# Activation-table ordering around the gate computations, and a rescheduled w_ada stream that borrows value slots

A Trainium2 kernel in Tile, reviewed for correctness before it was run.

## The reference

~~~python
import jax, jax.numpy as jnp
from jax import lax
import numpy as np
D_MODEL = 1024
BATCH = 1
SEQ = 128
DEPTH = 1
DEC_BATCH = 1
DEC_SEQ = 1024
PAST_LEN = 128
GRID_W = 64
GLA_HEADS = 4
GLA_DK = D_MODEL // 16
GLA_DV = D_MODEL // 8
GLA_LOWRANK = 16
GLA_GATE_NORM = 16.0
HGRN_HEADS = 4
HGRN_EXPAND = D_MODEL // 8
HGRN_DV = D_MODEL // 8
GLA_KW = GLA_HEADS * GLA_DK
GLA_VW = GLA_HEADS * GLA_DV
HGRN_KW = HGRN_HEADS * HGRN_EXPAND
HGRN_VW = HGRN_HEADS * HGRN_DV
IN_SIZES = (GLA_KW, GLA_KW, GLA_VW, GLA_VW, 2 * GLA_LOWRANK, HGRN_KW, 2 * HGRN_KW, HGRN_VW, HGRN_VW)
IN_WIDTH = GLA_KW * 2 + GLA_VW * 2 + 2 * GLA_LOWRANK + HGRN_KW * 3 + HGRN_VW * 2
FFN_HIDDEN = ((8 * D_MODEL // 3 + 127) // 128) * 128
CONV_W = 3
CHUNK = 16
EPS = 1e-6
kernel_name = 'hybrid_gla_hgrn2_diffusion_step'
def rmsnorm(x, g):
    xf = x.astype(jnp.float32)
    y = xf * lax.rsqrt(jnp.mean(xf * xf, axis=-1, keepdims=True) + EPS)
    return (y * g.astype(jnp.float32)).astype(x.dtype)
def chunk_gated_linear(q, k, v, log_f, s0):
    B, H, T, DK = q.shape
    DV = v.shape[-1]
    N = T // CHUNK
    f32 = jnp.float32
    q = q.astype(f32).reshape(B, H, N, CHUNK, DK)
    k = k.astype(f32).reshape(B, H, N, CHUNK, DK)
    v = v.astype(f32).reshape(B, H, N, CHUNK, DV)
    b = jnp.cumsum(log_f.astype(f32).reshape(B, H, N, CHUNK, DK), axis=3)
    b_last = b[:, :, :, -1:, :]
    lower = jnp.tril(jnp.ones((CHUNK, CHUNK), dtype=bool))[:, :, None]
    rel = b[:, :, :, :, None, :] - b[:, :, :, None, :, :]
    decay = jnp.exp(jnp.where(lower, rel, -jnp.inf))
    scores = jnp.einsum('bhnid,bhnijd,bhnjd->bhnij', q, decay, k)
    o_intra = jnp.einsum('bhnij,bhnjv->bhniv', scores, v)
    q_in = q * jnp.exp(b)
    k_out = k * jnp.exp(b_last - b)
    f_chunk = jnp.exp(b_last[:, :, :, 0, :])
    def step(S, xs):
        qc, kc, vc, fc = xs
        o = jnp.einsum('bhcd,bhdv->bhcv', qc, S)
        S = fc[..., None] * S + jnp.einsum('bhcd,bhcv->bhdv', kc, vc)
        return S, o
    xs = (jnp.moveaxis(q_in, 2, 0), jnp.moveaxis(k_out, 2, 0), jnp.moveaxis(v, 2, 0), jnp.moveaxis(f_chunk, 2, 0))
    s_final, o_inter = lax.scan(step, s0.astype(f32), xs)
    o = o_intra + jnp.moveaxis(o_inter, 0, 2)
    return o.reshape(B, H, T, DV), s_final
def bidir_scan(q, k_fwd, k_bwd, v, logf_fwd, logf_bwd, s0_fwd, s0_bwd):
    flip = lambda t: jnp.flip(t, axis=2)
    o_f, s_f = chunk_gated_linear(q, k_fwd, v, logf_fwd, s0_fwd)
    o_b, s_b = chunk_gated_linear(flip(q), flip(k_bwd), flip(v), flip(logf_bwd), s0_bwd)
    return o_f + flip(o_b), s_f, s_b
def to_heads(t, n):
    B, T, W = t.shape
    return t.reshape(B, T, n, W // n).transpose(0, 2, 1, 3)
def hybrid_mixer(h, s_gla, s_hgrn, w_in, w_gla_up, b_gla, lb, gla_norm, hgrn_norm, w_out):
    B, T, _ = h.shape
    offsets = np.cumsum(IN_SIZES)[:-1].tolist()
    q_a, k_a, v_a, g_a, lr_a, q_b, f_b, i_b, g_b = jnp.split(h @ w_in, offsets, axis=-1)
    lr = lr_a.reshape(B, T, 2, GLA_LOWRANK)
    alpha_logit = jnp.einsum('btdr,drk->dbtk', lr, w_gla_up) + b_gla[:, None, None, :]
    log_alpha = jax.nn.log_sigmoid(alpha_logit.astype(jnp.float32)) / GLA_GATE_NORM
    qa = to_heads(q_a, GLA_HEADS) * (GLA_DK ** -0.5)
    ka = to_heads(k_a, GLA_HEADS)
    va = to_heads(v_a, GLA_HEADS)
    o_a, sa_f, sa_b = bidir_scan(qa, ka, ka, va, to_heads(log_alpha[0], GLA_HEADS), to_heads(log_alpha[1], GLA_HEADS), s_gla[:, 0], s_gla[:, 1])
    o_a = rmsnorm(o_a.transpose(0, 2, 1, 3).astype(h.dtype), gla_norm) * jax.nn.silu(g_a).reshape(B, T, GLA_HEADS, GLA_DV)
    f_raw = f_b.reshape(B, T, 2, HGRN_KW).astype(jnp.float32)
    log_f = jnp.logaddexp(jnp.log(lb), jnp.log1p(-lb) + jax.nn.log_sigmoid(f_raw))
    i_gate = -jnp.expm1(log_f)
    qb = to_heads(q_b, HGRN_HEADS)
    vb = to_heads(i_b, HGRN_HEADS)
    o_h, sb_f, sb_b = bidir_scan(qb, to_heads(i_gate[:, :, 0], HGRN_HEADS), to_heads(i_gate[:, :, 1], HGRN_HEADS), vb, to_heads(log_f[:, :, 0], HGRN_HEADS), to_heads(log_f[:, :, 1], HGRN_HEADS), s_hgrn[:, 0], s_hgrn[:, 1])
    o_h = rmsnorm(o_h.transpose(0, 2, 1, 3).astype(h.dtype), hgrn_norm) * jax.nn.silu(g_b).reshape(B, T, HGRN_HEADS, HGRN_DV)
    merged = jnp.concatenate([o_a.reshape(B, T, GLA_VW), o_h.reshape(B, T, HGRN_VW)], axis=-1)
    new_gla = jnp.stack([sa_f, sa_b], axis=1).astype(s_gla.dtype)
    new_hgrn = jnp.stack([sb_f, sb_b], axis=1).astype(s_hgrn.dtype)
    return merged @ w_out, new_gla, new_hgrn
def dw_conv(u, conv_w, conv_b, grid):
    B, T, C = u.shape
    if grid:
        rows = T // GRID_W
        img = u.reshape(B, rows, GRID_W, C)
        out = lax.conv_general_dilated(img, conv_w[:, :, None, :], (1, 1), 'SAME', dimension_numbers=('NHWC', 'HWIO', 'NHWC'), feature_group_count=C)
        out = out.reshape(B, T, C)
    else:
        out = lax.conv_general_dilated(u, conv_w[CONV_W // 2][:, None, :], (1,), 'SAME', dimension_numbers=('NWC', 'WIO', 'NWC'), feature_group_count=C)
    return out + conv_b
def conv_ffn(h, w_up, conv_w, conv_b, w_down, grid):
    u = dw_conv(h @ w_up, conv_w, conv_b, grid)
    gate, up = jnp.split(u, 2, axis=-1)
    return (jax.nn.silu(gate) * up) @ w_down
def trunk_layer(x, mod, s_gla, s_hgrn, norm1, norm2, w_in, w_gla_up, b_gla, lb, gla_norm, hgrn_norm, w_out, w_ffn_up, ffn_conv, b_ffn_conv, w_ffn_down, grid):
    shift1, scale1, gate1, shift2, scale2, gate2 = jnp.split(mod, 6, axis=-1)
    h = rmsnorm(x, norm1) * (1 + scale1) + shift1
    mix, new_gla, new_hgrn = hybrid_mixer(h, s_gla, s_hgrn, w_in, w_gla_up, b_gla, lb, gla_norm, hgrn_norm, w_out)
    x = x + gate1 * mix
    h = rmsnorm(x, norm2) * (1 + scale2) + shift2
    x = x + gate2 * conv_ffn(h, w_ffn_up, ffn_conv, b_ffn_conv, w_ffn_down, grid)
    return x, new_gla, new_hgrn
def setup_inputs(seed: int = 0) -> dict:
    key = jax.random.key(seed)
    ks = jax.random.split(key, 24)
    n = lambda i, shape: jax.random.normal(ks[i], shape, jnp.float32)
    return {
        'x_prompt': n(0, (BATCH, SEQ, D_MODEL)),
        'x_sample': n(1, (DEC_BATCH, DEC_SEQ, D_MODEL)),
        'state_gla': 0.5 * n(2, (DEC_BATCH, DEPTH, 2, GLA_HEADS, GLA_DK, GLA_DV)),
        'state_hgrn': 0.5 * n(3, (DEC_BATCH, DEPTH, 2, HGRN_HEADS, HGRN_EXPAND, HGRN_DV)),
        'c': n(4, (DEC_BATCH, D_MODEL)),
        'c_ctx': n(5, (D_MODEL,)),
        'w_ada': 0.5 * D_MODEL ** -0.5 * n(6, (DEPTH, D_MODEL, 6 * D_MODEL)),
        'b_ada': 0.02 * n(7, (DEPTH, 6 * D_MODEL)),
        'norm1': 1.0 + 0.02 * n(8, (DEPTH, D_MODEL)),
        'norm2': 1.0 + 0.02 * n(9, (DEPTH, D_MODEL)),
        'w_in': D_MODEL ** -0.5 * n(10, (DEPTH, D_MODEL, IN_WIDTH)),
        'w_gla_up': GLA_LOWRANK ** -0.5 * n(11, (DEPTH, 2, GLA_LOWRANK, GLA_KW)),
        'b_gla': 0.1 * n(12, (DEPTH, 2, GLA_KW)),
        'hgrn_lb': 0.5 * n(13, (DEPTH + 1, 2, HGRN_KW)),
        'gla_norm': 1.0 + 0.02 * n(14, (DEPTH, GLA_DV)),
        'hgrn_norm': 1.0 + 0.02 * n(15, (DEPTH, HGRN_DV)),
        'w_out': D_MODEL ** -0.5 * n(16, (DEPTH, D_MODEL, D_MODEL)),
        'w_ffn_up': D_MODEL ** -0.5 * n(17, (DEPTH, D_MODEL, 2 * FFN_HIDDEN)),
        'ffn_conv': (CONV_W * CONV_W) ** -0.5 * n(18, (DEPTH, CONV_W, CONV_W, 2 * FFN_HIDDEN)),
        'b_ffn_conv': 0.02 * n(19, (DEPTH, 2 * FFN_HIDDEN)),
        'w_ffn_down': FFN_HIDDEN ** -0.5 * n(20, (DEPTH, FFN_HIDDEN, D_MODEL)),
        'final_norm': 1.0 + 0.02 * n(21, (D_MODEL,)),
    }
def reference(x_prompt, x_sample, state_gla, state_hgrn, c, c_ctx, w_ada, b_ada, norm1, norm2, w_in, w_gla_up, b_gla, hgrn_lb, gla_norm, hgrn_norm, w_out, w_ffn_up, ffn_conv, b_ffn_conv, w_ffn_down, final_norm):
    lb_all = jnp.cumsum(jax.nn.softmax(hgrn_lb.astype(jnp.float32), axis=0), axis=0)
    bp = x_prompt.shape[0]
    zero_gla = jnp.zeros((bp, 2, GLA_HEADS, GLA_DK, GLA_DV), state_gla.dtype)
    zero_hgrn = jnp.zeros((bp, 2, HGRN_HEADS, HGRN_EXPAND, HGRN_DV), state_hgrn.dtype)
    xp, xs = x_prompt, x_sample
    gla_states, hgrn_states = [], []
    for l in range(DEPTH):
        mod_ctx = (jax.nn.silu(c_ctx) @ w_ada[l] + b_ada[l])[None, None, :]
        mod_lat = (jax.nn.silu(c) @ w_ada[l] + b_ada[l])[:, None, :]
        layer_w = (norm1[l], norm2[l], w_in[l], w_gla_up[l], b_gla[l], lb_all[l], gla_norm[l], hgrn_norm[l], w_out[l], w_ffn_up[l], ffn_conv[l], b_ffn_conv[l], w_ffn_down[l])
        xp, sg, sh = trunk_layer(xp, mod_ctx, zero_gla, zero_hgrn, *layer_w, grid=False)
        gla_states.append(sg)
        hgrn_states.append(sh)
        xs, _, _ = trunk_layer(xs, mod_lat, state_gla[:, l], state_hgrn[:, l], *layer_w, grid=True)
    y_prompt = rmsnorm(xp, final_norm)
    y_sample = rmsnorm(xs, final_norm)
    new_state_gla = jnp.stack(gla_states, axis=1)
    new_state_hgrn = jnp.stack(hgrn_states, axis=1)
    return (y_prompt, y_sample, new_state_gla, new_state_hgrn)
_drawn_inputs = setup_inputs
def setup_inputs(seed=0):
    import zlib
    import numpy as np
    out = dict(_drawn_inputs(seed))
    spreads = {}
    factors = {'state_gla': 8.0,
     'state_hgrn': 7.513,
     'norm2': 8.0,
     'gla_norm': 8.0,
     'hgrn_norm': 8.0,
     'b_ffn_conv': 8.0,
     'final_norm': 2.749}
    for name, (base, spread) in spreads.items():
        noise = np.random.default_rng([zlib.crc32(name.encode()), seed]).standard_normal(out[name].shape)
        drawn = base * np.exp(spread * noise) if base else spread * noise
        out[name] = __import__('jax').numpy.asarray(drawn.astype(out[name].dtype))
    for name, factor in factors.items():
        out[name] = (out[name] * factor).astype(out[name].dtype)
    return out
~~~

## The kernel before

This version passed the check below.

Parts that the change does not touch are left out, as marked.

~~~python
from contextlib import ExitStack, nullcontext
from itertools import chain
import concourse.bass as bass
import concourse.tile as tile
from concourse import mybir
from concourse._compat import with_exitstack
F32 = mybir.dt.float32
F32R = mybir.dt.float32r
BF16 = mybir.dt.bfloat16
U8 = mybir.dt.uint8
AF = mybir.ActivationFunctionType
ALU = mybir.AluOpType
PSUM = bass.MemoryType.PSUM
DRAM = bass.MemoryType.DRAM
P = 128
D = 1024
NS = 1024
NT = 1152
NTILE = 9
KT = 8
BL = 384
NHID = 22
NPAIR = 11
HID = 2816
GRID = 64
BURST_AHEAD = 1000
NLOW = 5
LB = 32
NROW = 16
EPS = 1e-6
def aps(t, off, dims, p0=0, p1=P):
    b = t[p0:p1, off : off + 1]
    return bass.AP(b.tensor, b.offset, [list(b.ap[0])] + [list(d) for d in dims])
def flat(t):
    n = len(t.shape)
    if n == 2:
# ... lines 37 to 40 left out
def kernel_body(ctx: ExitStack, tc: tile.TileContext, ins, outs, stop=None):
    nc = tc.nc
    y_prompt, y_sample, new_gla, new_hgrn = outs
    def pool(stack, name, bufs, space=None, side=None):
# ... lines 45 to 47 left out
        return stack.enter_context(tc.tile_pool(name=name, bufs=bufs, reuse_waits="tile", **kw))
    mm = nc.tensor.matmul
    anchor = {}
    def split_lo(eng, out, full, hi):
        return eng.tensor_tensor(out, full, hi.bitcast(F32), op=ALU.subtract)
    const = pool(ctx, "const", 1)
    es_w = ExitStack()
    mixc = pool(es_w, "mixc", 1)
    rawp = pool(es_w, "raw", 2)
    wpa = {"h": pool(es_w, "wh", 3), "l": pool(es_w, "wl", 3)}
    dram = pool(ctx, "dram", 1, DRAM)
    masks = mixc.tile([P, 7, P], U8, name="masks")
    low_masks = mixc.tile([P, NLOW, LB], U8, name="low_masks")
    ident = const.tile([P, P], F32, name="ident")
    mhalf = const.tile([P, 1], F32, name="mhalf")
    nc.gpsimd.memset(mhalf, -0.5)
    one_c = const.tile([P, 1], F32, name="one_c")
    nc.gpsimd.memset(one_c, 1.0)
    scr_merged = [[dram.tile([P, 2, 2, BL], F32, name=f"scr_m{p}_{b}") for b in range(3)] for p in range(4)]
    scr_wo = [dram.tile([P, 2, D], F32, name=f"scr_wo{f}") for f in range(8)]
    scr_x1 = [dram.tile([P, D], F32, name=f"scr_x1_{t}") for t in range(NTILE)]
    scr_pre = [dram.tile([P, D], F32, name=f"scr_pre_{t}") for t in range(6)]
    scr_lr = [dram.tile([P, BL], F32, name=f"scr_lr{b}") for b in range(3)]
    scr_mod = {g: dram.tile([P, 512], F32, name=f"scr_mod{g}") for g in "BC"}
    scr_g = [dram.tile([P, NT], F32, name=f"scr_g{c}") for c in range(NHID)]
    scr_s = [dram.tile([P, 4, 512], F32, name=f"scr_s{j}") for j in range(NPAIR)]
    scr_t = [dram.tile([NPAIR, P, 512], F32, name=f"scr_t{i}") for i in range(4)]
    def x_src(t):
        return ins["x_prompt"][0] if t == 8 else ins["x_sample"][0, t * P : (t + 1) * P, :]
    slots = {"w": [wpa], "raw": [rawp], "n": 0, "fixed": None, "raws": []}
    def turn(key):
        slots["n"] += 1
        return slots[key][slots["n"] // 2 % len(slots[key])]
    def next_raw():
        slots["raws"].append(slots["raws"].pop(0))
        return slots["raws"][-1]
    def load_w(srcs, shape, eng):
        if slots["fixed"]:
            raw = next_raw()
            hi, lo = slots["fixed"].pop(0)
            slots["fixed"].append((hi, lo))
        else:
            wp = turn("w")
            raw = turn("raw").tile([P] + shape, F32, name="raw", tag="raw")
            hi = wp["h"].tile([P] + shape, F32R, name="wh", tag="wh")
            lo = wp["l"].tile([P] + shape, F32R, name="wl", tag="wl")
        if isinstance(srcs, (list, tuple)):
            n = shape[-1] // len(srcs)
            for i, src in enumerate(srcs):
                anchor["load"] = nc.sync.dma_start(raw[..., i * n : (i + 1) * n], src)
        else:
            anchor["load"] = nc.sync.dma_start(raw, srcs)
        nc.scalar.activation(hi, raw, AF.Copy)
        split_lo(eng, lo, raw, hi)
        return hi, lo
    def split_w_out(f):
        for i, t in enumerate(load_w(w_out[f * P : (f + 1) * P, :], [D], nc.gpsimd)):
            nc.gpsimd.dma_start(scr_wo[f][:, i, :], t.bitcast(F32))
    def reload_w_out(f):
        slots["n"] += 1
        wp = turn("w")
        hi = wp["h"].tile([P, D], F32R, name="wh", tag="wh")
        lo = wp["l"].tile([P, D], F32R, name="wl", tag="wl")
# ... lines 111 to 174 left out
    PRODUCTS = {
# ... lines 176 to 183 left out
    def load_pair(p, j):
        a, b = PRODUCTS[p](j)
        return load_w([a, b], [2 * 512], nc.gpsimd if p == 1 and j < 6 else nc.vector)
    def seq_product(p):
        for j in range(NPAIR):
# ... lines 189 to 197 left out
    def prefetch_w(limit=99):
        slots = 0
        k = pos["used"]
        while k < pos["end"] and slots + seq[k][0] <= min(limit, pos["slots"]):
            slots += seq[k][0]
            if k >= pos["issued"]:
# ... lines 204 to 232 left out
    crow = rowp.tile([16, P], F32, name="crow")
# ... lines 234 to 244 left out
    csil = rowp.tile([16, P], F32, name="csil")
    nc.scalar.activation(csil, crow, AF.Sigmoid)
    nc.vector.tensor_tensor(csil, csil, crow, op=ALU.mult)
    cT = mixc.tile([P, KT, 32], F32, name="cT")
    nc.vector.memset(cT, 0.0)
    pt = ps_x.tile([P, 512], F32, name="x", tag="x")
    nc.tensor.transpose(pt[:, 0:16], csil, ident[0:16, 0:16])
    nc.vector.tensor_copy(cT[:, :, 0:2], pt[:, 0:16].rearrange("p (v k) -> p k v", v=2))
    def ada_mm(ps, piece, kt, js):
        for i, j in enumerate(js):
            mm(
# ... lines 256 to 265 left out
    def ada_cols(g, js, dst):
        pt = ps_x.tile([P, 4, P], F32, name="x", tag="x")
# ... lines 268 to 271 left out
    vrow = rowp.tile([P, P], F32, name="vrow")
# ... lines 273 to 287 left out
    vcol = const.tile([P, P], F32, name="vcol")
    x_in = {}
    def load_x(t):
        x_in[t] = (xp if t > 5 else wap_).tile([P, D], F32, name="xt", tag="xt" if t > 5 else "wa")
        nc.sync.dma_start(x_in[t], x_src(t))
    def rstd_of(sq_pool, x, tag):
        junk = sq_pool.tile([P, D], BF16, name="junk", tag="junk" + tag, bufs=1)
        st = sq_pool.tile([P, 2], F32, name="st", tag="st" + tag, bufs=4)
# ... lines 296 to 302 left out
    modA = [rowp.tile([2 * 32, 512], F32, name=f"modA{i}") for i in range(2)]
# ... lines 304 to 313 left out
    for i in range(2):
        ps = (ps_a, ps_mm)[i].tile([2 * 32, 512], F32, name="ada", tag=("ada", "mm")[i])
        psA.append(ps)
        for kt in range(KT):
            wa = wap_.tile([P, 2, 512], F32, name="wa", tag="wa")
# ... lines 319 to 336 left out
    wlr = rowp.tile([P, KT, 32], F32, name="wlr")
# ... lines 338 to 343 left out
    pt = ps_x.tile([P, 512], F32, name="x", tag="x")
    nc.tensor.transpose(pt[:, 0:P], vrow, ident)
    nc.vector.tensor_copy(vcol, pt[:, 0:P])
    s1 = [mixc.tile([P, 4, 2], F32, name=f"s1_{i}") for i in range(2)]
    b1 = [mixc.tile([P, 4, 2], F32, name=f"b1_{i}") for i in range(2)]
    def ada_first(i):
        nc.vector.tensor_tensor(modA[i], psA[i], modA[i], op=ALU.add)
        pt = ps_x.tile([P, 4, P], F32, name="x", tag="x")
# ... lines 352 to 364 left out
    lbt = mixc.tile([P, 4, 8], F32, name="lbt")
# ... lines 366 to 373 left out
    lb_c = mixc.tile([P, 8], F32, name="lb_c")
    om_c = mixc.tile([P, 8], F32, name="om_c")
    nc.vector.tensor_tensor(lb_c, lbt[:, 1, :], lbt[:, 3, :], op=ALU.mult)
    nc.vector.tensor_tensor(om_c, lbt[:, 2, :], lbt[:, 3, :], op=ALU.mult)
    def modulate(g, xns, s, b, hi, lo, psum, tpool, lo_eng, each=None, t_act=(), kts=range(KT)):
        for kt in kts:
            pool_, tag = psum[kt % len(psum)]
            pt = pool_.tile([P, BL], F32, name="x", tag=tag)
            for i in range(3):
                nc.tensor.transpose(pt[:, i * P : (i + 1) * P], xns[i][:, kt * P : (kt + 1) * P], ident)
            t = tpool.tile([P, BL], F32, name="tt", tag="tt")
            parts = [(0, BL, 1)] if g < 2 else [(0, 2 * P, 1), (2 * P, BL, 0)]
            for c0, c1, v in parts:
                if kt in t_act:
                    nc.scalar.activation(
                        t[:, c0:c1], pt[:, c0:c1], AF.Identity, scale=s(kt, v), bias=b(kt, v)
                    )
                    continue
# ... lines 392 to 400 left out
    h1h = [[hp.tile([P, BL], F32R, name=f"h1h{k}", tag="h") for _ in range(3)] for k in range(KT)]
    h1l = [[hp.tile([P, BL], F32R, name=f"h1l{k}", tag="h") for _ in range(3)] for k in range(KT)]
    def proj_d(w, b):
        hi, lo = w
        ps = ps_mm.tile([P, BL], F32, name="mm", tag="mm")
# ... lines 406 to 411 left out
    def new_pj(nm):
        return pjp.tile([P, BL], F32, name=nm, tag="pj")
    def evac(ps, nm, scale=1.0):
        t = new_pj(nm)
        nc.scalar.activation(t, ps, AF.Copy, scale=scale)
        return t
    first_q, first_k = {}, {}
    for g in (2, 1, 0):
# ... lines 420 to 423 left out
        plr = ps_mm.tile([P, BL], F32, name="mm", tag="mm")
# ... lines 425 to 434 left out
        for i in range(2):
            if g == 2 and i == 1:
                ada_first(1)
            modulate(
# ... lines 439 to 445 left out
                tp,
                (nc.vector,) if g == 2 and i == 0 else (nc.gpsimd, nc.vector),
                lr_part,
                (1, 3, 5) if g == 2 else (2, 5),
                range(4 * i, 4 * i + 4),
            )
        lrs = tp.tile([P, BL], F32, name="lrs", tag="lrs", bufs=1)
# ... lines 453 to 465 left out
    mraw = wap_.tile([P, 7, P], F32, name="mraw", tag="wa")
# ... lines 467 to 471 left out
    s2 = const.tile([P, KT, 2], F32, name="s2")
    b2 = const.tile([P, KT, 2], F32, name="b2")
    gate1, conv_c, last_head, w_late, again = {}, [], [], {}, {}
    vp = pool(es1, "v", 4)
    fbp = pool(es1, "fb", 2)
    kp = pool(es1, "k", 2)
    qp = pool(es1, "q", 5)
# ... lines 479 to 484 left out
    BN = [slice(b * BL, (b + 1) * BL) for b in range(3)]
    ORDER = (2, 1, 0)
    T_ORDER = (6, 7, 8, 3, 4, 5, 0, 1, 2)
    def proj_d_steps(w, b, done):
        hi, lo = w
        ps = ps_mm.tile([P, BL], F32, name="mm", tag="mm")
# ... lines 491 to 498 left out
    def proj_t_steps(w, t, done):
        ps = ps_mm.tile([P, 2 * P], F32, name="mm", tag="mm")
        ts_ = slice(t % 3 * P, (t % 3 + 1) * P)
        n = 0
        for kt in range(KT):
# ... lines 504 to 509 left out
            yield 3 * 2 * P
    def cols_steps(into, nm, scale=1.0):
        w = next_w()
        for b in ORDER:
            def done(ps, b=b):
                into[b] = evac(ps, nm, scale)
            yield from proj_d_steps(w, b, done)
    def v_steps(into):
        w = next_w()
        vs = [vp.tile([P, NTILE, P], F32, name="v", tag="v") for _ in range(2)]
# ... lines 520 to 525 left out
    def g_steps(into, norm_col):
        w = next_w()
        for b in range(3):
            def done(ps, b=b):
                g = new_pj("g")
                nc.scalar.activation(g, ps, AF.Sigmoid)
                nc.vector.scalar_tensor_tensor(
                    g, ps, vcol[:, norm_col : norm_col + 1], g, op0=ALU.mult, op1=ALU.mult
                )
                into[b] = g
            yield from proj_d_steps(w, b, done)
    D_COLS, V_COLS = 9 * KT * BL, 3 * NTILE * KT * 2 * P
# ... lines 538 to 552 left out
    def fill_steps():
        es_h.close()
        late = again["late"] = pool(ctx, "late", 1, side="right")
        gate1[1] = late.tile([P, D], F32, name="gate1_1", tag="gate")
        conv_c.append(late.tile([P, 396], F32, name="convc"))
        mh7 = late.tile([P, 3, 2, BL], F32R, name="mh7", tag="mh7")
# ... lines 559 to 563 left out
        for g in "BC":
            modr[g] = rawp.tile([P, 512], F32, name="modr", tag="raw")
            nc.sync.dma_start(modr[g], scr_mod[g])
        ws = list(next_ws(3))
        def load_merged(b, p):
            if p < 3:
                t = mht.tile([P, 2, 2, BL], F32R, name="mh", tag="mh")
                nc.sync.dma_start(t.bitcast(F32), scr_merged[p][b])
            else:
                t = mhs.tile([P, 1, 2, BL], F32R, name="mh6", tag="mh6")
# ... lines 574 to 578 left out
        for f in range(3, 7):
            t = wop.tile([P, 2, D], F32R, name="wo", tag="wo")
# ... lines 581 to 590 left out
        for j in range(2):
            pt = ps_mm.tile([P, 512], F32, name="mm", tag="mm")
# ... lines 593 to 596 left out
        for b in range(2):
# ... lines 598 to 600 left out
            for i in range(3):
                t = 3 * b + i
                xs = flat(vp.tile([P, NTILE, P], F32, name="v", tag="v"))
                nc.sync.dma_start(xs[:, 0:D], x_src(t))
                ts_ = slice(i * P, (i + 1) * P)
                for half in range(2):
                    cs = slice(half * 512, (half + 1) * 512)
                    ps = ps_mm.tile([P, 512], F32, name="mm", tag="mm")
                    for f in range(7):
                        for n, (a, wi) in enumerate(((0, 0), (0, 1), (1, 0))):
                            lhs = ms[f // 2][:, f % 2, a, ts_]
                            mm(ps, lhs, ws[f][wi][:, cs], start=(f + n == 0), stop=(f == 6 and n == 2))
                        if f == 6:
                            e = evp.tile([P, 512], F32, name="ev", tag="ev")
# ... lines 615 to 618 left out
                if t == 0:
                    cv = ins["ffn_conv"].rearrange("o a b (k p) -> (o a b k) p", p=P)
                    cr = flat(vp.tile([P, NTILE, P], F32, name="v", tag="v"))
# ... lines 622 to 624 left out
                if t == 2:
                    for j in range(4):
                        pt = ps_x.tile([P, 512], F32, name="x", tag="x")
# ... lines 628 to 632 left out
    FILL_COLS = 12 * 21 * 512
    REST_COLS = FILL_COLS // 3
    parts = [(v_steps, (groups[0].v,), V_COLS)]
    pairs = {}
    def part_cols(into, nm, scale=1.0):
        parts.append((cols_steps, (into, nm, scale), D_COLS))
    def part_v(into):
        parts.append((v_steps, (into,), V_COLS))
# ... lines 641 to 661 left out
    GOALS = [0] + [c * D_COLS for c in (5.5, 11.5, 18.1, 23.7, 28.6)] + [30 * D_COLS + FILL_COLS - REST_COLS]
    wupp = pool(es1, "wup", 1)
    def start_group(u):
        if u.gla:
            u.wup = wupp.tile([P, 2, P], F32, name="wup4", tag="wup")
            nc.sync.dma_start(u.wup, ins["w_gla_up_pad"][u.tau])
            src = [
                ins["state_gla"][0, 0, d, 2 * u.tau : 2 * u.tau + 2].rearrange("h k v -> (h k) v") for d in range(2)
            ]
            u.new = lambda d: new_gla[0, 0, d, 2 * u.tau : 2 * u.tau + 2].rearrange("h k v -> (h k) v")
        else:
            src = [ins["state_hgrn"][0, 0, d, u.hd] for d in range(2)]
            u.new = lambda d: new_hgrn[0, 0, d, u.hd]
        for d, st, c in ((0, u.stf, 0), (1, u.stb, 7)):
            st[c] = stp.tile([P, P], F32, name="st", tag="st")
            nc.sync.dma_start(st[c], src[d])
    def gates(u, b):
        fb = fbp.tile([P, 2, BL], F32, name="fb", tag="fb")
        k = kp.tile([P, 2, BL], F32, name="k", tag="k")
        if u.gla:
            lrs = op_.tile([P, BL], F32, name="lr", tag="on")
            nc.sync.dma_start(lrs, scr_lr[b])
            pss, bcs = [], []
            for d in range(2):
                ps = ps_o.tile([P, BL], F32, name="o", tag="o")
                mm(ps, u.wup[:, d, :], lrs, start=True, stop=True)
                bc = vcol[:, col["b_gla"] + 2 * d + u.tau : col["b_gla"] + 2 * d + u.tau + 1]
                first = nc.scalar.activation(k[:, d, :], ps, AF.Abs, bias=bc)
                pss.append(ps)
                bcs.append(bc)
            with tc.issue_after(first.ins):
                ld = nc.scalar.preload_act_table_set("natural_log_exp_and_others")
            with tc.issue_after(ld.ins):
                for d in range(2):
                    a = k[:, d, :]
                    f = fb[:, 1 - d, :]
                    nc.scalar.activation(a, a, AF.Exp, scale=-1.0)
                    nc.scalar.activation(a, a, AF.Ln, bias=one_c[:, 0:1])
                    nc.vector.tensor_scalar(f, pss[d], bcs[d], 0.0, op0=ALU.add, op1=ALU.min)
                    nc.vector.tensor_tensor(f, f, a, op=ALU.subtract)
                    nc.scalar.activation(f, f, AF.Exp, scale=1.0 / 16.0)
            nc.scalar.activation(k[:, 0, :], u.k[b], AF.Copy)
            nc.vector.tensor_copy(k[:, 1, :], u.k[b])
            return fb, k, u.k[b]
        for i, src in ((1, u.f[b]), (0, u.bb[b])):
            dd = 0 if i == 1 else 1
            oc = om_c[:, 4 * dd + u.hd : 4 * dd + u.hd + 1]
            lc = lb_c[:, 4 * dd + u.hd : 4 * dd + u.hd + 1]
            nc.scalar.activation(fb[:, i, :], src, AF.Sigmoid)
            nc.scalar.activation(k[:, dd, :], src, AF.Sigmoid, scale=-1.0)
            nc.vector.tensor_scalar(fb[:, i, :], fb[:, i, :], oc, lc, op0=ALU.mult, op1=ALU.add)
            nc.vector.tensor_scalar(k[:, dd, :], k[:, dd, :], oc, None, op0=ALU.mult)
        k0 = flat(sp.tile([P, 3, P], F32, name="k0", tag="S"))
        nc.gpsimd.tensor_tensor(k0, k[:, 0, :], k[:, 1, :], op=ALU.add)
        return fb, k, k0
    def levels(u, b, fb, k, k0):
        q = u.q[b]
        Q = qp.tile([P, 2, BL], F32, name="Q", tag="Q")
        Qf_, kf_, ff_ = flat(Q), flat(k), flat(fb)
        nc.vector.tensor_tensor(Q, fb, q.unsqueeze(1).to_broadcast([P, 2, BL]), op=ALU.mult)
        S = [sp.tile([P, 3, P], F32, name="S", tag="S") for _ in u.heads]
        SL = [S_[:, :, 0:LB] for S_ in S]
# ... lines 724 to 726 left out
        def mixed(src, lev):
            h, NB = halves(lev)
            t = mp.tile([P, BL], F32, name="m15", tag="m15")
            nc.scalar.activation(
                aps(t, 0, [[2 * h, NB], [h, 2], [1, h]]), aps(src, 0, [[2 * h, NB], [BL + h, 2], [1, h]]), AF.Copy
            )
            return t
        def update(lev):
# ... lines 735 to 743 left out
            nc.vector.tensor_tensor(t2, t2, aps(ff_, h - 1, [[BL, 2], [2 * h, NB]]), op=ALU.mult)
        def queries(lev, src, i, j, r0, r1):
            c = i * P + j * LB
            if lev < NLOW:
                h = 1 << max(lev, 0)
                if src is not Q:
                    return src[r0:r1, c : c + LB]
                return aps(Qf_, c, [[2 * h, LB // (2 * h)], [BL + h, 2], [1, h]], r0, r1)
            w = LB << (lev - NLOW)
            o = 1 - j * LB // w % 2
            c = i * P + j * LB // (2 * w) * 2 * w + o * w
            return (src[r0:r1, o] if src is Q else src[r0:r1])[:, c : c + w]
        def burst(*parts):
            widths = [LB << max(lev - NLOW, 0) for lev, _, _ in parts]
            pss = [ps_lv.tile([P, 3 * sum(widths)], F32, name="lv", tag="lv") for _ in u.heads]
# ... lines 759 to 762 left out
            last = None
            with tc.high_priority(offset=BURST_AHEAD):
                for (lev, keys, src), got in zip(parts[::-1], strips[::-1]):
                    for i in range(3):
                        for j in range(P // LB):
                            js = slice(j * LB, (j + 1) * LB)
                            for ps, (r0, r1) in zip(got, u.heads):
                                with tc.issue_after(last.ins) if last is not None else nullcontext():
                                    last = mm(
                                        ps[js, i, :],
                                        keys[r0:r1, i * P + j * LB : i * P + (j + 1) * LB],
                                        queries(lev, src, i, j, r0, r1),
                                        start=True,
                                        stop=True,
# ... lines 777 to 793 left out
        for SL_, ps in zip(SL, diag):
            nc.scalar.activation(SL_, ps, AF.Copy, scale=2.0 if u.gla else 1.0)
        keep(0, s0)
        update(0)
        yield last
        for lev in (1, 3, 5):
# ... lines 800 to 811 left out
            if lev == 5:
                tl = sm.tile([P, 2, 3], F32, name="tl", tag="tl")
# ... lines 814 to 817 left out
    def state_steps(u, b, k):
        tl = u.tot[b]
        for i in (2, 1, 0):
            c = 3 * b + i
            need = [d for d in range(2) if not (d == 0 and c == 7) and not (d == 1 and c == 0)]
            yield "keys", 0
            pku = ps_x.tile([P, 4, P], F32, name="x", tag="x")
# ... lines 825 to 827 left out
            kts = ktp.tile([P, 2, P], F32, name="kt", tag="kt")
# ... lines 829 to 831 left out
            for d in need:
                for v, (r0, r1) in zip(u.v, u.heads):
                    anchor["mm"] = mm(pu[r0:r1, d, :], kts[:, d, r0:r1], v[:, c, :], start=True, stop=True, skip_group_check=True)
            if c == 8:
                for d in range(2):
                    o = stp.tile([P, P], F32, name="st", tag="st")
                    nc.scalar.activation(o, pu[:, d, :], AF.Copy)
                    nc.gpsimd.dma_start(u.new(d), o)
            else:
                if 0 in need:
                    u.stf[c + 1] = stp.tile([P, P], F32, name="st", tag="st")
                    nc.scalar.activation(u.stf[c + 1], pu[:, 0, :], AF.Copy)
                if 1 in need:
                    u.stb[c - 1] = stp.tile([P, P], F32, name="st", tag="st")
                    nc.vector.scalar_tensor_tensor(
                        u.stb[c - 1], u.stb[c], tl[:, 0, i : i + 1], pu[:, 1, :], op0=ALU.mult, op1=ALU.add
                    )
            if b == 0 and i == 0:
                for c in range(7):
                    nc.vector.scalar_tensor_tensor(
# ... lines 852 to 858 left out
    def out_first(u, i, b):
        r0, r1 = u.heads[i]
        S, Q = u.res[b][0][i], u.res[b][1]
        po = ps_o.tile([P, 3, P], F32, name="o", tag="o")
        for j in range(3):
            c = 3 * b + j
            o = po[:, j, :]
            cs = slice(j * P, (j + 1) * P)
            anchor["mm"] = mm(o, S[:, j, :], u.v[i][:, c, :], start=True, stop=(c == 8))
            if c < 8:
                mm(o, Q[r0:r1, 1, cs], u.stf[c][r0:r1, :], start=False, stop=False)
                anchor["mm"] = mm(o, Q[r0:r1, 0, cs], u.stb[c][r0:r1, :], start=False, stop=True)
        return out_norm(u, po)
    def out_norm(u, po):
        on = (pjp if u is groups[5] else op_).tile([P, 3, P], F32, name="on", tag="pj" if u is groups[5] else "on")
        ss = sm.tile([P, 2, 3], F32, name="ss", tag="ss")
# ... lines 875 to 878 left out
        for j in range(3):
            nc.scalar.activation(on[:, j, :], po[:, j, :], AF.Copy, scale=ss[:, 1, j : j + 1])
        return on
    def out_inter(u, b):
        Q = u.res[b][1]
        pos_ = [ps_o.tile([P, 3, P], F32, name="o", tag="o") for _ in u.heads]
        for j in range(2 if b == 2 else 3):
            c = 3 * b + j
            for d, st in ((1, u.stf[c]), (0, u.stb[c])):
                for po, (r0, r1) in zip(pos_, u.heads):
                    anchor["mm"] = mm(
                        po[:, j, :],
                        Q[r0:r1, d, j * P : (j + 1) * P],
                        st[r0:r1, :],
                        start=(j == 0 and d == 1),
                        stop=False,
                        skip_group_check=True,
                    )
        return pos_
    def out_scores(u, b, pos_):
        for S_, v, po in zip(u.res[b][0], u.v, pos_):
            for j in range(3):
                anchor["mm"] = mm(
                    po[:, j, :], S_[:, j, :], v[:, 3 * b + j, :], start=False, stop=(j == 2), skip_group_check=True
                )
        return [out_norm(u, po) for po in pos_]
    merged_done = set()
    def out_second(u, i, b, on):
        pt = ps_o.tile([P, BL], F32, name="o", tag="o")
        for j in range(3):
            nc.tensor.transpose(pt[:, j * P : (j + 1) * P], on[:, j, :], ident)
        rs = flat(on)
        nc.vector.tensor_tensor(rs, pt, u.g[i][b], op=ALU.mult)
        if u is groups[5]:
# ... lines 913 to 915 left out
        hi, lo = op_.tile([P, BL], F32R, name="hi", tag="on"), rs.bitcast(F32R)
# ... lines 917 to 922 left out
    def out_steps(u):
        if u.gla:
            for b, (first, second) in enumerate(((7, 9), (10, 12), (15, 17)) if u.tau == 0 else ((9, 11), (12, 14), (15, 17))):
                yield "half", first
                pos_ = out_inter(u, b)
                yield "full", first
                ons = out_scores(u, b, pos_)
                for i, on in enumerate(ons):
# ... lines 931 to 943 left out
    class Steps:
        def __init__(self, it):
            self.it = it
            self.next = next(it, None)
        def step(self, kind, slot=99):
            if self.next is None or self.next[0] != kind or self.next[1] > slot:
                return False
            self.next = next(self.it, None)
            return True
# ... lines 953 to 955 left out
    ada_todo = [(g, kt, half) for g in "BC" for kt in range(KT) for half in range(2)]
    ada_ps = {}
    ada_open = []
    def ada_load():
        if ada_todo:
            g, kt, half = ada_todo.pop(0)
            piece = rawp.tile([P, 4, 256], F32, name="raw", tag="raw")
            n0 = "ABC".index(g) * 2048
            src = w_ada[kt * P : (kt + 1) * P, n0 : n0 + 2048].rearrange("p (j h n) -> p h j n", j=4, h=2)
            nc.sync.dma_start(piece, src[:, half])
            ada_open.append((g, kt, half, piece))
    def ada_product():
        if not ada_open:
            return
        g, kt, half, piece = ada_open.pop(0)
        if kt == 0 and half == 0:
            ada_ps[g] = ps_a.tile([P, 512], F32, name="ada", tag="ada")
        for j in range(4):
            mm(
                ada_ps[g][32 * j : 32 * j + 32, half * 256 : (half + 1) * 256],
                cT[:, kt, :],
                piece[:, j, :],
                start=(kt == 0 and half == 0),
                stop=(kt == KT - 1 and half == 1),
                skip_group_check=True,
            )
        if kt == KT - 1 and half == 1:
            modr[g] = rawp.tile([P, 512], F32, name="modr", tag="raw")
# ... lines 984 to 989 left out
    steps, streamed = all_steps(), 0
    def stream(goal, after):
        nonlocal streamed
        while streamed < goal:
            with tc.issue_after(after.ins) if after is not None else nullcontext():
                got = next(steps, None)
            if got is None:
# ... lines 997 to 1000 left out
    for n, u in enumerate(groups):
# ... lines 1002 to 1006 left out
        for bi, b in enumerate(ORDER):
            fb, k, k0 = ready
            lv = levels(u, b, fb, k, k0)
            for slot in range(8):
                at = 8 * bi + slot
                last = anchor["mm"] = next(lv)
                if 2 <= n < 5 and slot % 2 == 0:
                    with tc.issue_after(last.ins):
                        with tc.high_priority(offset=BURST_AHEAD):
                            ada_product()
                        ada_load()
                with tc.issue_after(last.ins):
                    outs_.step("half", at)
                    states.step("product")
                if slot == 5 and (b > 0 or n < 5):
                    if b > 0:
                        ready = gates(u, b - 1)
# ... lines 1024 to 1026 left out
                for part in range(2):
                    with tc.issue_after(last.ins):
                        if part == 0:
                            states.step("keys")
                        outs_.step("full", at)
                        if part == 1:
                            outs_.step("full", at)
                    goal = GOALS[n] + (GOALS[n + 1] - GOALS[n]) * (16 * bi + 2 * slot + part + 1) / 48
                    stream(goal, None if n == bi == 0 else anchor["mm"] if n == 5 else last)
            drain(lv)
            states.drain()
# ... lines 1038 to 1041 left out
    for it in (states, outs_):
        while it.next is not None:
            it.step(it.next[0])
            tail += 1
            stream(GOALS[6] + REST_COLS * tail / 13, anchor["mm"])
    drain(steps)
    while ada_todo or ada_open:
        ada_load()
        ada_product()
    es1.close()
# ... lines 1052 to 1061 left out
    HB = {"h": {}, "l": {}}
    h2a = pool(es_h2, "h2a", 1, side="right")
    for nm in ("b11", "b21"):
        for x in "hl":
            HB[x][nm] = h2a.tile([P, 4, 512], F32R, name=f"{nm}{x}")
    RAW = {
        (i, j): h2a.tile([P, 4, 512], F32, name=f"rb{i}{j}", tag=f"r{i}{j}") for i in range(2) for j in range(2)
    }
    h2t = pool(es_h2, "h2t", 1, side="right")
    modr["B"] = h2t.tile([P, 512], F32, name="modrB", tag="t1h")
    nc.sync.dma_start(modr["B"], scr_mod["B"])
    convc = conv_c[0]
    def gate_bc(stack_pool, g, js, v, nm, t=None):
        if g not in modr:
            modr[g] = stack_pool.tile([P, 512], F32, name="modr" + g)
            nc.sync.dma_start(modr[g], scr_mod[g])
        if t is None:
            t = stack_pool.tile([P, D], F32, name=nm)
        for half, j in enumerate(js):
            pt = ps_p.tile([P, 512], F32, name="x", tag="x")
# ... lines 1082 to 1091 left out
    def modulate2(g, xns):
        for kt in range(KT):
            pt = ps_p.tile([P, BL], F32, name="x", tag="x")
            for i in range(3):
                anchor["turned"] = nc.tensor.transpose(
                    pt[:, i * P : (i + 1) * P], xns[i][:, kt * P : (kt + 1) * P], ident
                )
            if g == 2 and kt == 0:
                again["p"] = again["late"].tile([P, KT, P], F32, name="raw_p", tag="gate")
# ... lines 1101 to 1106 left out
            for c0, c1, v, dst in parts:
                if kt % 2:
                    nc.scalar.activation(
                        dst, pt[:, c0:c1], AF.Identity, scale=s2[:, kt, v : v + 1], bias=b2[:, kt, v : v + 1]
                    )
                else:
                    nc.vector.tensor_scalar(
                        dst, pt[:, c0:c1], s2[:, kt, v : v + 1], b2[:, kt, v : v + 1], op0=ALU.mult, op1=ALU.add
                    )
    def split_h(nm, raw, eng, cs=slice(0, 512)):
        hi, lo = HB["h"][nm][:, :, cs], HB["l"][nm][:, :, cs]
        first = nc.scalar.activation(hi, raw, AF.Copy)
        return first, split_lo(eng, lo, raw, hi)
    w7 = w_late[7]
    for g in range(3):
        us = [ps_u.tile([P, D], F32, name="u", tag="u") for _ in range(3)]
        xns, xts = [], []
        def lhs(f):
            if f == 7:
                mhl = last_head[g]
            else:
                mhl = mhp.tile([P, 2, BL], F32R, name="mh", tag="mh")
                nc.sync.dma_start(mhl.bitcast(F32), scr_merged[f // 2][g][:, f % 2])
            if f == 7 and g == 1:
                gate1[0] = gate_bc(gp, "B", (0, 1), 0, "gate1_0")
            if f == 0 or g < 2:
                for i in range(3):
                    xts.append(xp2.tile([P, D], F32, name="xt2", tag="xt2"))
                    nc.sync.dma_start(xts[i], scr_pre[3 * g + i] if g < 2 else x_src(3 * g + i))
            return mhl[:, 0, :], mhl[:, 1, :]
        def done(i):
            t = 3 * g + i
            xt = xts[i]
            x1 = x1p.tile([P, D], F32, name="x1", tag="x1")
# ... lines 1141 to 1144 left out
            xn = xnp2.tile([P, D], F32, name="xn2", tag="xn2")
            nc.scalar.activation(xn, x1, AF.Copy, scale=st[:, 1:2])
            xns.append(xn)
        if g < 2:
# ... lines 1149 to 1155 left out
        else:
            order = (1, 2, 0, 3, 4, 5, 6, 7)
            for fs in [(f,) for f in order[:5]] + [order[5:]]:
# ... lines 1159 to 1161 left out
                for i in range(3):
                    for f, w, l in part:
                        for n, (a, wi) in enumerate(((0, 0), (0, 1), (1, 0))):
                            for half in range(2):
                                cs = slice(half * 512, (half + 1) * 512)
                                mm(
                                    us[i][:, cs],
                                    l[a][:, i * P : (i + 1) * P],
                                    w[wi][:, cs],
                                    start=(f == 1 and n == 0),
                                    stop=(f == 7 and n == 2),
                                )
# ... lines 1174 to 1183 left out
    ra = wup.tile([P, 4, 4, P], F32, name="ra")
    W = {k: wup.tile([P, 9, 4, P], F32R, name=f"wu{k}") for k in "hl"}
    sr = wup.tile([P, 4, 4, P], F32, name="sr")
    es3 = ExitStack()
    accp = pool(es3, "acc", 1)
    accs = [accp.tile([P, NT], F32, name=f"acc{i}") for i in range(4)]
    p1_t = accp.tile([P, 512], F32, name="cp1")
    h2b = pool(es_h2, "h2b", 1, side="right")
    for x in "hl":
        HB[x]["t1"] = h2t.tile([P, 4, 512], F32R, name=f"t1{x}", tag=f"t1{x}")
    for nm in ("b22", "p", "t2"):
        for x in "lh":
            HB[x][nm] = h2b.tile([P, KT, P] if nm == "p" else [P, 4, 512], F32R, name=f"{nm}{x}")
# ... lines 1197 to 1218 left out
    SLOT = plan_slots([dict(zip(("21", "22", "11", "12", "s1", "s4", "s2", "s3"), (6, 7, 4, 0, 3, 8, 2, 5)))])
# ... lines 1220 to 1310 left out
    for nm, i in (("t3", 0), ("t4", 1)):
        for x, j in (("h", 0), ("l", 1)):
            HB[x][nm] = h2a.tile([P, 4, 512], F32R, name=f"{nm}{x}", tag=f"r{i}{j}")
    parts("t3", tmp[0:2])
    late = again["late"].tile([P, 2304], F32, name="late", tag="mh7")
    ss_t = late[:, 0:2048].rearrange("p (i n) -> p i n", i=4)
    pt_t = late[:, 2048:2304]
    u2p5 = again["late"].tile([P, 2, 512], F32, name="u2p5", tag="gate")
# ... lines 1319 to 1341 left out
    sums_todo = []
    def sum_copy(i, src):
        sums_todo.append(lambda: nc.gpsimd.dma_start(sums[i], src))
    def sum_add(i, src):
        for q in range(0, P, 32):
            qs = slice(q, q + 32)
# ... lines 1348 to 1391 left out
    def chained(fn):
        with tc.issue_after(anchor["pe"].ins) if "pe" in anchor else nullcontext():
            anchor["pe"] = fn()
    def copy(nm, src):
        nc.scalar.activation(copies[nm], src, AF.Copy)
    def up(c, p):
        if p in (2, 3, 5):
            Z, Y = u[c][0][:, 0:512], u[c][0][:, 512:NS]
        else:
            X = u[c][1][:, 0:512]
# ... lines 1402 to 1434 left out
    def prompt_columns(c):
        pp = ps_p.tile([P, 2, P], F32, name="x", tag="x")
# ... lines 1437 to 1458 left out
    for c in range(NHID + 1):
        n = c + 1 if c + 1 < NHID else None
        if c < NHID:
            acc[c] = conv_tiles(c)
            u[c] = [ps_u.tile([P, NS], F32, name="u", tag="u")]
        if c == 0:
            u[0].append(ps_u.tile([P, NS], F32, name="u", tag="u"))
# ... lines 1466 to 1483 left out
        if c > 0:
            up(c, 2)
            up(c, 3)
            u[c].append(ps_u.tile([P, NS], F32, name="u", tag="u"))
            up(c, 1)
        pks[c] = ps_p.tile([P, 2 * P], F32, name="x", tag="x")
# ... lines 1490 to 1498 left out
        F, S = u[c]
# ... lines 1500 to 1524 left out
    slots["fixed"] += [tuple(wpc.tile([P, D], F32R, name=f"w{k}{i}") for k in "hl") for i in range(3)]
    slots["raws"] = [flat(t[:, 2 * i : 2 * i + 2]) for t in (ra, sr) for i in range(2)]
    slots["raws"] += [wpc.tile([P, D], F32, name=f"raw{i}") for i in range(2)]
# ... lines 1528 to 1534 left out
    fn = gpp.tile([P, D], F32, name="fn")
    gate2 = {}
    modr["C"] = gpp.tile([P, 512], F32, name="modrC")
# ... lines 1538 to 1540 left out
    def make_gates():
        for v in (1, 0):
            gate2[v] = gpp.tile([P, D], F32, name=f"gate2_{v}")
            for half in range(2):
                pt = ps_c[half].tile([P, 512], F32, name="yb", tag="yb")
# ... lines 1546 to 1549 left out
    g_ph = gpp.tile([P, NHID, P], F32R, name="g_ph")
    g_pl = gpp.tile([P, NHID, P], F32R, name="g_pl")
# ... lines 1552 to 1561 left out
    def load_y(t):
        ys[t] = yp.tile([P, D], F32, name=f"y{t}", tag=f"y{4 if t == 8 else t}")
        with tc.issue_after(anchor["load"].ins):
            nc.sync.dma_start(ys[t], scr_x1[t])
        sq[t] = smp.tile([P, 4], F32, name=f"sq{t}", tag=f"sq{t}")
    HF = (lo_f, hi_f)
    def add_gated(t, half, src, op=ALU.add):
        e = ep.tile([P, 512], F32, name="e", tag="e")
        nc.vector.tensor_tensor(e, src, gate2[0 if t == 8 else 1][:, HF[half]], op=ALU.mult)
        nc.vector.tensor_tensor(ys[t][:, HF[half]], ys[t][:, HF[half]], e, op=op)
    def square(t, half):
        junk = ep.tile([P, 512], BF16, name="junk2", tag="junk2")
        nc.scalar.activation(junk, ys[t][:, HF[half]], AF.Square, accum_out=sq[t][:, half : half + 1])
    def finish(t, first):
        y, q = ys[t], sq[t]
        last = 1 - first
# ... lines 1578 to 1611 left out
    def copy_bank(into, nm):
        def done(i):
            into[i] = cp.tile([P, 512], F32, name=nm, tag=nm)
            nc.scalar.activation(into[i], xb[i], AF.Copy)
        return done
    def bank(pool_, nm):
        return [p.tile([P, 512], F32, name=nm, tag=nm) for p in pool_ for _ in range(2)]
# ... lines 1619 to 1622 left out
    def with_copy(t, half, src, into, op):
        def done(i):
            e = ep.tile([P, 512], F32, name="e", tag="e")
# ... lines 1626 to 1663 left out
_INS = [
# ... lines 1665 to 1668 left out
_OUTS = [
# ... lines 1670 to 1688 left out
def build(nc, shapes, outs_kind="ExternalOutput", stop=None):
    ins = {
        n: nc.dram_tensor(f"in_{n}_dram", s, dt, kind="ExternalInput").ap() for n, (s, dt) in shapes.items()
    }
    outs = [
        nc.dram_tensor(f"out_{i}_dram", s, F32, kind="ExternalOutput").ap() for i, (s, _) in enumerate(_OUTS)
# ... lines 1695 to 1709 left out
~~~

## The change

The change keeps the scalar engine from bouncing between activation tables. Output-gate and HGRN sigmoids are ordered behind the last GLA `Exp`, and the exp/log table preload is ordered behind the last output-gate sigmoid. It also starts the streamed w_ada products for modulation groups B and C one block later. From the third block of group 2 onward their pieces load into free slots of the `v` pool, which leaves the two `raw` slots to the weight stream.

~~~diff
--- before.py
+++ after.py
@@ -47,8 +47,10 @@
             kw["side"] = side
         return stack.enter_context(tc.tile_pool(name=name, bufs=bufs, reuse_waits="tile", **kw))
     mm = nc.tensor.matmul
     anchor = {}
+    def after(key):
+        return tc.issue_after(anchor[key].ins) if key in anchor else nullcontext()
     def split_lo(eng, out, full, hi):
         return eng.tensor_tensor(out, full, hi.bitcast(F32), op=ALU.subtract)
     const = pool(ctx, "const", 1)
     es_w = ExitStack()
@@ -527,9 +529,10 @@
         w = next_w()
         for b in range(3):
             def done(ps, b=b):
                 g = new_pj("g")
-                nc.scalar.activation(g, ps, AF.Sigmoid)
+                with after("exp"):
+                    anchor["sigmoid"] = nc.scalar.activation(g, ps, AF.Sigmoid)
                 nc.vector.scalar_tensor_tensor(
                     g, ps, vcol[:, norm_col : norm_col + 1], g, op0=ALU.mult, op1=ALU.mult
                 )
                 into[b] = g
@@ -688,9 +691,9 @@
                 bc = vcol[:, col["b_gla"] + 2 * d + u.tau : col["b_gla"] + 2 * d + u.tau + 1]
                 first = nc.scalar.activation(k[:, d, :], ps, AF.Abs, bias=bc)
                 pss.append(ps)
                 bcs.append(bc)
-            with tc.issue_after(first.ins):
+            with tc.issue_after(first.ins), after("sigmoid"):
                 ld = nc.scalar.preload_act_table_set("natural_log_exp_and_others")
             with tc.issue_after(ld.ins):
                 for d in range(2):
                     a = k[:, d, :]
@@ -698,18 +701,19 @@
                     nc.scalar.activation(a, a, AF.Exp, scale=-1.0)
                     nc.scalar.activation(a, a, AF.Ln, bias=one_c[:, 0:1])
                     nc.vector.tensor_scalar(f, pss[d], bcs[d], 0.0, op0=ALU.add, op1=ALU.min)
                     nc.vector.tensor_tensor(f, f, a, op=ALU.subtract)
-                    nc.scalar.activation(f, f, AF.Exp, scale=1.0 / 16.0)
+                    anchor["exp"] = nc.scalar.activation(f, f, AF.Exp, scale=1.0 / 16.0)
             nc.scalar.activation(k[:, 0, :], u.k[b], AF.Copy)
             nc.vector.tensor_copy(k[:, 1, :], u.k[b])
             return fb, k, u.k[b]
         for i, src in ((1, u.f[b]), (0, u.bb[b])):
             dd = 0 if i == 1 else 1
             oc = om_c[:, 4 * dd + u.hd : 4 * dd + u.hd + 1]
             lc = lb_c[:, 4 * dd + u.hd : 4 * dd + u.hd + 1]
-            nc.scalar.activation(fb[:, i, :], src, AF.Sigmoid)
-            nc.scalar.activation(k[:, dd, :], src, AF.Sigmoid, scale=-1.0)
+            with after("exp"):
+                nc.scalar.activation(fb[:, i, :], src, AF.Sigmoid)
+                nc.scalar.activation(k[:, dd, :], src, AF.Sigmoid, scale=-1.0)
             nc.vector.tensor_scalar(fb[:, i, :], fb[:, i, :], oc, lc, op0=ALU.mult, op1=ALU.add)
             nc.vector.tensor_scalar(k[:, dd, :], k[:, dd, :], oc, None, op0=ALU.mult)
         k0 = flat(sp.tile([P, 3, P], F32, name="k0", tag="S"))
         nc.gpsimd.tensor_tensor(k0, k[:, 0, :], k[:, 1, :], op=ALU.add)
@@ -955,12 +959,16 @@
                 self.step(self.next[0])
     ada_todo = [(g, kt, half) for g in "BC" for kt in range(KT) for half in range(2)]
     ada_ps = {}
     ada_open = []
-    def ada_load():
+    def ada_load(spare=False):
         if ada_todo:
             g, kt, half = ada_todo.pop(0)
-            piece = rawp.tile([P, 4, 256], F32, name="raw", tag="raw")
+            if spare:
+                piece = flat(vp.tile([P, NTILE, P], F32, name="v", tag="v"))[:, 0:1024]
+                piece = piece.rearrange("p (j n) -> p j n", j=4)
+            else:
+                piece = rawp.tile([P, 4, 256], F32, name="raw", tag="raw")
             n0 = "ABC".index(g) * 2048
             src = w_ada[kt * P : (kt + 1) * P, n0 : n0 + 2048].rearrange("p (j h n) -> p h j n", j=4, h=2)
             nc.sync.dma_start(piece, src[:, half])
             ada_open.append((g, kt, half, piece))
@@ -1009,13 +1017,13 @@
             lv = levels(u, b, fb, k, k0)
             for slot in range(8):
                 at = 8 * bi + slot
                 last = anchor["mm"] = next(lv)
-                if 2 <= n < 5 and slot % 2 == 0:
+                if (2, 1) <= (n, bi) and n < 5 and slot % 2 == 0:
                     with tc.issue_after(last.ins):
                         with tc.high_priority(offset=BURST_AHEAD):
                             ada_product()
-                        ada_load()
+                        ada_load(spare=(n, bi) >= (2, 2))
                 with tc.issue_after(last.ins):
                     outs_.step("half", at)
                     states.step("product")
                 if slot == 5 and (b > 0 or n < 5):
~~~

## The check

The check is the build for the chip, then a run in the instruction-level simulator with its race detector on. The run must end, and the outputs must be finite and agree with the reference within bounds. The ways it can end:

A. it passes
B. a data race: two accesses to the same memory (SBUF, PSUM or DRAM) that nothing orders, a PSUM bank conflict among them
C. a semaphore race: a wait that different increments can meet, or an increment or clear that is not ordered with a wait and can change what the wait sees
D. deadlock or hang: instructions wait on each other for ever, whether the build finds the cycle, the simulator stops, or the run times out
E. NaN or inf turns up in an output or on the way
F. wrong values: finite, but they differ from the reference by more than the check allows
G. a read of memory that was never written or still holds another tile's data, or an access out of bounds
H. the build refuses the kernel: no space, an operand or instruction that the hardware rules do not allow, or a check of the builder such as low-precision accumulation
I. the chip stops the program with an error

## The review, before the run

**w_ada stream: counting pieces against calls (least trusted)**

`ada_todo` holds 2 groups × `KT`=8 × 2 halves = 32 pieces. The last piece is ("C", 7, 1).

Each visit calls `ada_product()` first and `ada_load(...)` second. Visit i therefore multiplies piece i−1 and loads piece i, so 32 pieces need 33 visits.

- Before: `2 <= n < 5 and slot % 2 == 0` gave 3 groups × 3 blocks × 4 slots = 36 visits. That covers every product with three to spare.
- After: `(2, 1) <= (n, bi) and n < 5` gives 8 visits in group 2, 12 in group 3 and 12 in group 4, which is 32. All 32 pieces are loaded, but only 31 are multiplied.

The missing product is the one that matters. `if kt == KT - 1 and half == 1:` for "C" closes the accumulation and leads to the evacuation that fills `scr_mod["C"]`. In the shown code that product now runs only in `while ada_todo or ada_open:`, which comes after `drain(steps)`.

`fill_steps` is part of `steps`. It executes `for g in "BC": ... nc.sync.dma_start(modr[g], scr_mod[g])`. The fill begins once about 30·`D_COLS` have been streamed. `GOALS` runs from 28.6·`D_COLS` to about 33.1·`D_COLS` over group 5, so the fill starts roughly a third of the way through that group. At the latest it is traced by `drain(steps)`, still before the final loop.

The read of `scr_mod["C"]` thus precedes its only write in program order. Tile's dependency tracking cannot repair this: it sees a read with no earlier writer, and then orders the later write behind that read. The DRAM tile is uninitialised when read. C holds scale2 and gate2, so the fill's copy most likely feeds `s2`. `scr_mod["B"]` is complete, because its product 16 lies well inside the loop. None of the shown lines flushes `ada_open` at the start of group 5.

**Borrowed `v` slots**

- `vp` has 4 buffers. The goals fit an order of two GLA groups followed by four HGRN heads.
- At (2, 2), `at` is 16. The second GLA group's last `out_scores` is scheduled from slot 15, so its two slots free up about then.
- In group 4 the next value pair holds two slots and group 3's value keeps one. At least one slot remains for pieces, and each product precedes the next load, so the stream serialises but still advances.
- Piece 32 holds its slot until the late product. The `xs` tiles can use other slots, and that product does not depend on them, so no cycle appears.

**Shapes and initialisation**

The flattened tile has 9·128 = 1152 columns, and 1024 are used as `(j n)` with j=4. This matches `src[:, half]` of [P, 4, 256]. Only written columns are read. The dtype stays F32.

**PSUM**

The `ada` bank keeps `start` on the first piece and `skip_group_check=True`. Its matmul order is unchanged, so no new bank sharing arises.

**`issue_after` edges**

- `anchor["exp"]`, `anchor["sigmoid"]` and the table preload are all on the scalar engine.
- Every edge runs from an earlier traced instruction to a later one, so the edges alone form no cycle.
- `stream(goal, after)` shadows the helper only inside its own body, where the parameter is meant.
- The `with` blocks in `done` do not span a `yield`.
- A residual risk remains: a gate sigmoid waiting for a `pj` slot now holds back the GLA preload. If that slot's release depends on later gates, the build would deadlock. The pool size is not shown.

**Numerics and table choice**

Results are unchanged. The edges only move instructions within one engine's order, and data dependencies are still tracked.

**Chances**

A 0.10, B 0.02, C 0.01, D 0.12, E 0.11, F 0.03, G 0.57, H 0.03, I 0.01.

Forecast: G.

## The result

The version produced NaN or inf.

~~~text
NonfiniteError: scr_modC_118 has 65536 nan elements, 100%
~~~

## The repair

A later version passed the same check. Against the failing version:

~~~diff
--- before.py
+++ after.py
@@ -1012,19 +1012,19 @@
         if n == 0:
             start_group(u)
             ready = gates(u, 2)
         for bi, b in enumerate(ORDER):
             fb, k, k0 = ready
             lv = levels(u, b, fb, k, k0)
             for slot in range(8):
                 at = 8 * bi + slot
                 last = anchor["mm"] = next(lv)
-                if (2, 1) <= (n, bi) and n < 5 and slot % 2 == 0:
+                if (2, 0, 6) <= (n, bi, slot) < (5, 0, 0) and slot % 2 == 0:
                     with tc.issue_after(last.ins):
                         with tc.high_priority(offset=BURST_AHEAD):
                             ada_product()
                         ada_load(spare=(n, bi) >= (2, 2))
                 with tc.issue_after(last.ins):
                     outs_.step("half", at)
                     states.step("product")
                 if slot == 5 and (b > 0 or n < 5):
                     if b > 0:
~~~

## Why

The fault is one visit too few to the w_ada stream, caused by the new condition `if (2, 1) <= (n, bi) and n < 5 and slot % 2 == 0:`.

`ada_todo` holds 2 groups × `KT`=8 × 2 halves = 32 pieces. Each visit calls `ada_product()` before `ada_load(...)`, so visit i multiplies the piece that visit i−1 loaded. 32 pieces therefore need 33 visits. The visits per version are:

- Before the change, groups 2, 3 and 4 gave 3 × 3 × 4 = 36 visits, three to spare.
- After it, group 2 gives 8 and groups 3 and 4 give 12 each, 32 in all.

Visit 32 falls at (4, 2, 6). It multiplies piece 31 and loads piece 32, which is ("C", 7, 1). That piece stays in `ada_open`.

Piece 32 is the one that satisfies `if kt == KT - 1 and half == 1:` for group C. The evacuation of the `ada` bank hangs on that test. The lines that store the result to `scr_mod["C"]` are left out, but no shown line writes it elsewhere. Among the shown lines the product now runs only in `while ada_todo or ada_open:`, after `drain(steps)`.

The reader is traced earlier. `fill_steps` belongs to the streamed steps and contains `nc.sync.dma_start(modr[g], scr_mod[g])` for both groups. `GOALS` takes group 5 from 28.6 to about 33.1 `D_COLS`. The fill begins near 30, so it starts inside group 5, and `drain(steps)` bounds it in any case.

In program order the read of `scr_mod["C"]` thus comes before its write. Dependency tracking finds no earlier writer to wait for; it can only put the later write behind the read. The read meets DRAM that was never written, which the simulator fills with NaN. The tile is `[P, 512]`, which is 128 × 512 = 65536 elements. That matches `scr_modC_118 has 65536 nan elements, 100%`. Group B is not named: its last piece is number 16, multiplied at visit 17.

The repair changes one line, to `if (2, 0, 6) <= (n, bi, slot) < (5, 0, 0) and slot % 2 == 0:`. It adds exactly one visit, slot 6 of the first block of group 2. The count becomes 1 + 8 + 12 + 12 = 33. Visit 33 at (4, 2, 6) multiplies piece 32, so the product that ends group C is traced before group 5 and before the fill. This cures the order of write and read and does not merely quiet the check. It leaves no visit to spare.

The `after("exp")` and `after("sigmoid")` edges, the table preload, and the pieces borrowed from `vp` stand unchanged in the version that passes. They have nothing to do with the failure. At the added visit `spare=(n, bi) >= (2, 2)` is false, so its piece uses `rawp`.

The message does not say which instruction read the tile. The load in `fill_steps` is the first shown reader, and further reads may lie in lines left out. How far the NaN would have spread is also not shown.

## On a chip

Yes, by the code: the fill would load whatever the scratch DRAM happened to hold as the modulation for group C, and the true values would be stored only afterwards. Columns 4096 to 6143 of the modulation are scale2 and gate2, so wrong outputs are likely, and they need not be finite. No chip run shows it.

## The review in hindsight

The review named the cause but chose another letter. The deciding step was the count: "33 visits" are needed, the new condition gives 32, and "All 32 pieces are loaded, but only 31 are multiplied." It then placed the missing product behind `drain(steps)` and the reader in `fill_steps` ahead of it, which fits the tool message, though that does not name the reader, and the one-line repair.

The slip was in turning this into a failure. It wrote "The DRAM tile is uninitialised when read" and gave G 0.57 against E 0.11. The read is of a whole DRAM scratch tile that exists and belongs to no earlier tile. Never-written memory is NaN in the simulator, so such a read can surface as a non-finite value, and here it did. Asking in what form the checker would see the unwritten tile would have moved weight from G to E.

The residual risk it noted, a deadlock over `pj` slots, did not come about: those lines pass unchanged. So do the borrowed `v` slots, for which it had found no cycle.

## What to carry to other kernels

When a change trims the trips of a loop that feeds a software pipeline, count the calls of each stage. With multiply-before-load, N pieces need N+1 visits, and a flush loop placed after the consumer does not make up for a missing one. Then check that the write that finishes the buffer is traced before the first read: dependency tracking cannot order a read behind a write that the code has not yet issued. In the simulator, an unwritten DRAM scratch tile can show itself as a tile that is 100% NaN.
